# A change to a kernel

A Trainium2 kernel in raw Bass. Each change is traced through the code before it is run; then its result is given, and at the end why.

## The inputs

From the reference program:

~~~python
D_MODEL = 1024
BATCH = 1
SEQ = 512
DEPTH = 1
N_MEM = 256
D_MIX = D_MODEL
D_HYENA = D_MIX // 2
HYENA_GROUPS = 8
HYENA_ORDER = 2
D_MLSTM = D_MIX - D_HYENA
MLSTM_HEADS = 4
MLSTM_HEAD_DIM = D_MLSTM // MLSTM_HEADS
MLSTM_CHUNK = 64
FILTER_BANDS = 16
FILTER_EMB = 1 + 2 * FILTER_BANDS
FILTER_HIDDEN = 64
FILTER_DIRS = 2
FILTER_CH = HYENA_ORDER * FILTER_DIRS * D_HYENA
FILTER_OUT_SCALE = 0.05
DECAY_TARGET = 1e-2
SHORT_DECAY_PCT = 0.3
LONG_DECAY_PCT = 1.5
XATTN_HEADS = 4
XATTN_HEAD_DIM = D_MODEL // XATTN_HEADS
D_FF = 4 * D_MODEL
EPS = 1e-6
HY_COLS = (HYENA_ORDER + 1) * D_HYENA
ML_QK_COLS = 2 * D_MLSTM
ML_GATE_COLS = 4 * MLSTM_HEADS
D_IN_PROJ = HY_COLS + ML_QK_COLS + 2 * D_MLSTM + ML_GATE_COLS
CHUNK = 64
CONV_WIDTH = D_MODEL
CONV_GROUPS = 16
CONV_K = 3
LRU_WIDTH = D_MODEL
LRU_HEADS = 16
LRU_HEAD_DIM = LRU_WIDTH // LRU_HEADS
LRU_CONV_K = 4
LRU_C = 8.0
D_FF_2 = ((-(-8 * D_MODEL // 3)) + 255) // 256 * 256
RMS_EPS = 1e-6
def setup_inputs(seed=0):
    out = dict(first_inputs(seed))
    for name, value in second_inputs(seed + 1).items():
        if name != "x":
            out[name + "_2"] = value
    return out
def setup_inputs(seed=0):
    import zlib
    import numpy as np
    out = dict(_drawn_inputs(seed))
    spreads = {}
    factors = {'hy_filt_freq1': 8.0,
     'hy_filt_freq2': 8.0,
     'hy_norm_g': 4.124,
     'ml_conv_b': 4.245,
     'ml_norm_g': 3.862,
     'norm_x_g': 8.0,
     'norm_mem_g': 8.0,
     'norm_ff_g': 2.793,
     'lru_ba_2': 24.096,
     'lru_bx_2': 8.0,
     'gate_bias_2': 8.0,
     'ln2_g_2': 4.804}
    for name, (base, spread) in spreads.items():
        noise = np.random.default_rng([zlib.crc32(name.encode()), seed]).standard_normal(out[name].shape)
        drawn = base * np.exp(spread * noise) if base else spread * noise
        out[name] = jnp.asarray(drawn.astype(out[name].dtype))
    for name, factor in factors.items():
        out[name] = (out[name] * factor).astype(out[name].dtype)
    return out
~~~

## The kernel

This version passes the check below. Parts that the changes do not touch are left out, as marked.

~~~python
import math
from contextlib import ExitStack
import numpy as np
import concourse.bass as bass
from concourse import mybir
F32 = mybir.dt.float32
F32R = mybir.dt.float32r
ALU = mybir.AluOpType
ACT = mybir.ActivationFunctionType
AX = mybir.AxisListType
P = 128
T = 512
TT = T // P
HALF = T // 2
D = 1024
KT = D // P
MEM = 256
# ... lines 18 to 24 stand in the diff
S_GATE = S_SPEC + N_SPEC
S_QK = S_GATE + N_GATE
S_Z = S_QK + N_QK
S_HY = S_Z + N_Z
S_WOUT = S_HY + 2 * N_HY + N_KV
# ... lines 30 to 32 left out
S_IN = S_FF + N_FF
# ... lines 34 to 40 left out
K_BANKS = (3, 4, 3, 4, 3, 1, 3, 1)
E_GATE = 0
E_QK = E_GATE + N_GATE
E_Z = E_QK + N_QK
E_WOUT = E_Z + N_Z
E_WQ = E_WOUT + N_SQ
E_XO = E_WQ + N_SQ
E_FF = E_XO + N_SQ
E_IN = E_FF + N_FF
E_MG = E_IN
# ... lines 51 to 56 stand in the diff
FFN_CHUNKS = (8, 8, 6)
COLUMNS = (("mix_g", 8), ("tc0", 12), ("tc1", 12), ("tc2", 12), ("tcb", 12), ("qc0", 8), ("qc1", 8), ("qc2", 8),
           ("qcb", 8), ("gate_b", 4), ("x_g", 8), ("mem_g", 8), ("ff_g", 8), ("fin_g", 8), ("ln1_g", 8),
           ("ca0", 8), ("ca1", 8), ("ca2", 8), ("cb0", 8), ("cb1", 8), ("cb2", 8), ("cb3", 8), ("cbb", 8),
           ("ba", 8), ("bx", 8), ("lam", 8), ("gba", 8), ("gbb", 8), ("ln2_g", 8), ("fin2_g", 8),
           ("hy_g", 4), ("ml_g", 4), ("fb1", 1), ("fr1", 1), ("fb2", 1), ("fr2", 1), ("sgn", 1), ("rate", 16), ("gain2", 8))
# ... lines 63 to 67 left out
NCOL = 304
assert _n <= NCOL
KB = 1024
# ... lines 71 to 77 left out
        self.eng, self.sem, self.n, self.off = eng, sem, 0, 0
# ... lines 79 to 85 left out
class _ChainLoop:
    def __init__(self, chain, times, per):
        self.chain, self.times, self.per = chain, times, per
# ... lines 89 to 94 left out
    def __exit__(self, *exc):
# ... lines 96 to 99 left out
        c.n = self.n0 + self.per * self.times
        return self.cm.__exit__(*exc)
def build(nc, A, out):
    ctx = ExitStack()
    with ctx:
        def at(name, cols, offset, dt=F32):
            return nc.alloc_sbuf_tensor_at("m_" + name, [P, cols], dt, offset=SBUF0 + offset)
        def sem(name):
            return ctx.enter_context(nc.semaphore(name))
        raw = at("raw", RING * STRIP, 0)
        w_lo = at("w_lo", RING * STRIP, 0, F32R)
        w_hi = at("w_hi", RING * STRIP, 16 * KB, F32R)
        h = at("h", KT * T, 96 * KB)
        XH = at("XH", KT * T, 64 * KB, F32R)
        XL = at("XL", KT * T, 80 * KB, F32R)
        YH = at("YH", KT * T, 160 * KB + 128, F32R)
        YL = at("YL", KT * T, 176 * KB + 128, F32R)
        YM = at("YM", 4 * T, 32 * KB, F32R)
        x_in = at("x_in", KT * T, 136 * KB + 128)
        sqx = at("sqx", KT * T, 96 * KB)
        taps = [at("taps0", 16 * T // 2, 32 * KB, F32R), at("taps1", 12 * T, 96 * KB, F32R),
                at("taps2", 8 * T, 136 * KB + 128, F32R), at("taps3", 2 * T, 188 * KB + 128, F32R),
# ... lines 122 to 128 stand in the diff
        red = at("red", T, 179 * KB + 128)
        xs = at("xs", 2 * T, 184 * KB + 128)
        Hc = at("Hc", 2 * TT * T, 152 * KB + 128)
        Hs = at("Hs", 2 * TT * T, 168 * KB + 128)
        HB = at("HB", 2 * T, 184 * KB + 128)
        TM = at("TM", 16 * T, 96 * KB)
# ... lines 135 to 157 left out
        NH = at("NH", KT * MEM, 48 * KB, F32R)
        NL = at("NL", KT * MEM, 56 * KB, F32R)
        K = at("K", KT * MEM, 80 * KB)
        V = at("V", 2 * D, 152 * KB + 128)
        OL = at("OL", KT * T, 48 * KB, F32R)
        Q = at("Q", KT * T, 136 * KB)
        PR = at("PR", 2 * TT * MEM, 112 * KB)
        PT = at("PT", 4 * T, 120 * KB)
# ... lines 166 to 184 left out
        small = 192 * KB
        const = at("const", NCOL + 4 * P, small + 256)
        sums = at("sums", 16, small + 256 + (NCOL + 4 * P) * 4)
        ident = const[:, NCOL:NCOL + P]
        ones = const[:, NCOL + P:NCOL + 2 * P]
        tri = [const[:, NCOL + 2 * P:NCOL + 3 * P], const[:, NCOL + 3 * P:NCOL + 4 * P]]
        rstd = at("rstd", T, small + 7712)
# ... lines 192 to 197 stand in the diff
        def dcol(name, k):
            return const[:, bass.ds(k + COL[name], 1)]
        ps = ctx.enter_context(nc.psum_tensor("ps", [P, 8, T], F32))
        def tile(buf, k):
            return buf[:, k * T:(k + 1) * T]
        def tap_pair(half, k):
            n = k * 2 + half
            at0 = (0, 4, 10, 14, 15, 16)
            home = next(i for i in range(5) if n < at0[i + 1])
            return taps[home][:, (n - at0[home]) * 2 * T:(n - at0[home] + 1) * 2 * T]
        def tap(kind, half, k):
            return tap_pair(half, k)[:, kind * T:(kind + 1) * T]
        def dtile(buf, k):
            return buf[:, bass.ds(k * T, T)]
        def f(ap):
            return ap.bitcast(F32)
        landed = [sem(f"landed{i}") for i in range(RING)]
        hi_ready = sem("hi_ready")
        lo_ready = sem("lo_ready")
        pe_done = sem("pe_done")
# ... lines 218 to 229 left out
        achain = sem("achain")
        f_hid = sem("f_hid")
        f_arg = sem("f_arg")
        f_zero = sem("f_zero")
        f_neg = sem("f_neg")
# ... lines 235 to 245 left out
        spec_out = sem("spec_out")
        f_sin = sem("f_sin")
        f_tap = sem("f_tap")
# ... lines 249 to 254 stand in the diff
        norm_two = sem("norm_two")
        norm_rstd = sem("norm_rstd")
        x_ready = sem("x_ready")
# ... lines 258 to 342 left out
        def weights(n, tt=None):
# ... lines 344 to 350 left out
        def _(sp):
# ... lines 352 to 367 left out
            with sp.Fori(0, full) as i:
                for u in range(RING):
                    sp.wait_ge(pe_done, i * RING + u + 1)
# ... lines 371 to 373 left out
            for u in range(rest):
                n = RING + full * RING + u
                sp.wait_ge(pe_done, n - RING + 1)
# ... lines 377 to 382 left out
        def _(pool):
            def low(slot):
                for part in range(2):
                    c = slice(slot * STRIP + part * (STRIP // 2), slot * STRIP + (part + 1) * (STRIP // 2))
                    nc.gpsimd.tensor_tensor(w_lo[:, c], raw[:, c], f(w_hi[:, c]), ALU.subtract).then_inc(lo_ready, 1)
            def lows(first, end):
                full, rest = divmod(end - first, RING)
                if full:
                    with pool.Fori(0, full) as i:
                        for u in range(RING):
                            pool.wait_ge(hi_ready, i * RING + (first + u + 1))
# ... lines 394 to 397 left out
            def product_low(o, j):
                pool.wait_ge(q_hi, o * TT + j + 1)
                b = (j % 2) * 2
                nc.gpsimd.tensor_tensor(QL[:, 2 * j * T:(2 * j + 2) * T], qs[:, b * T:(b + 2) * T],
                                        f(QH[:, 2 * j * T:(2 * j + 2) * T]), ALU.subtract).then_inc(p_ready, 1)
# ... lines 403 to 414 left out
        def _(pe):
            def three(dst, slot, k, xh, xl, first, last):
                c = slice(slot * STRIP + k * P, slot * STRIP + (k + 1) * P)
                pe.matmul(dst, w_hi[:, c], xh, start=first, stop=False)
                pe.matmul(dst, w_hi[:, c], xl, start=False, stop=False)
                return pe.matmul(dst, w_lo[:, c], xh, start=False, stop=last)
            def strip(n, slot, bank, xh, xl, kt=KT, taken=None, needs=None, counts=None, width=T):
                pe.wait_ge(lo_ready, (n + 1) * 2)
                if taken is not None:
                    pe.wait_ge(evac, taken)
                if needs is not None:
                    pe.wait_ge(*needs)
                for k in range(kt):
                    if counts is not None:
                        pe.wait_ge(counts[0], counts[1] + (k + 1))
                    mm = three(ps[:, bank, 0:width], slot, k, xh[:, k * width:(k + 1) * width],
                               xl[:, k * width:(k + 1) * width], k == 0, k == kt - 1)
                mm.then_inc(pe_done, 1)
            def square(s_first, e_first, xh, xl, ready=None, second=None):
                for u in range(N_SQ):
                    strip(s_first + u, (s_first + u) % RING, u % 4, xh, xl, taken=e_first + u - 3,
# ... lines 436 to 438 left out
            def norm(n):
                pe.wait_ge(norm_sum, n)
                pe.matmul(ps[:, 7, :], ones, acc[:], start=True, stop=True).then_inc(norm_all, 1)
            def unit(q):
# ... lines 443 to 448 stand in the diff
                elif q == 2:
# ... lines 450 to 456 stand in the diff
                                   start=True, stop=not at_zero)
                    if at_zero:
                        pe.wait_ge(ld_skip, 16)
                        pe.matmul(ps[:, b, :], ident[0:1, :], skip[0:1, o * T:(o + 1) * T], start=False, stop=True)
                mm.then_inc(f_tap, 1)
            def vo_strip(n, units):
                i, slot = n % 4, n % RING
                pe.wait_ge(lo_ready, (n + 1) * 2)
                if n == 4:
                    pe.wait_ge(f_sd, 2)
                for tt in range(TT):
                    for kk in range(2):
# ... lines 469 to 471 left out
                        a = slice(k * T + tt * P, k * T + (tt + 1) * P)
                        c = slice(slot * STRIP + kk * T, slot * STRIP + (kk + 1) * T)
                        dst = ps[:, n // 4 * 4 + tt, :]
                        pe.matmul(dst, XH[:, a], w_hi[:, c], start=(k == 0), stop=False)
                        pe.matmul(dst, XL[:, a], w_hi[:, c], start=False, stop=False)
                        mm = pe.matmul(dst, XH[:, a], w_lo[:, c], start=False, stop=(k == KT - 1))
                    if tt == TT - 1:
                        mm.then_inc(pe_done, 1)
# ... lines 480 to 482 left out
            pe.matmul(ps[0:64, 4, :], feat[0:33, T:T + 64], feat[0:33, 0:T], start=True, stop=True).then_inc(f_hid, 1)
            vo_strip(0, {})
            pe.wait_ge(f_sin, 1)
            pe.matmul(ps[:, 5, :], feat[0:64, T + 64:T + 192], hid[0:64, :], start=True, stop=True).then_inc(f_hid, 1)
# ... lines 487 to 490 left out
            for tt in range(TT):
                mm = pe.matmul(ps[:, 6, tt:tt + 1], acc[:, tt * P:(tt + 1) * P], ones[:, 0:1], start=True, stop=True)
            mm.then_inc(x_cols, 1)
            vo_strip(3, {1: 0, 3: 1})
            vo_strip(4, {2: 2, 3: 3})
            vo_strip(5, {1: 4, 3: 5})
# ... lines 497 to 524 stand in the diff
                                      ident)
                return mm
            def z_turn(m):
                pe.wait_ge(z_conv, m + 1)
                if m:
                    pe.wait_ge(z_kept, m)
                else:
                    pe.wait_ge(vo_kept, N_VO)
                transposed(4, 0).then_inc(z_turned, 1)
            def blocks(first, end):
                for b in range(first, end):
                    m, k = divmod(b, KT)
                    n = S_Z + m
                    if k == 0:
                        pe.wait_ge(lo_ready, (n + 1) * 2)
# ... lines 540 to 542 left out
                    mm = three(ps[:, 3 - m % 2, :], n % RING, k, tile(XH, k), tile(XL, k), k == 0, k == KT - 1)
                    if k == KT - 1:
                        mm.then_inc(pe_done, 1)
            blocks(0, BLOCKS_FIRST)
            pe.wait_ge(g_rows, 1)
            for q, src in enumerate((gA, gE)):
                if q:
                    pe.wait_ge(g_em, 1)
                for d in range(2):
                    for tt in range(TT):
                        c = q * 32 + (d * TT + tt) * 4
                        mm = pe.transpose(ps[:, 7, c:c + 4], src[0:4, d * T + tt * P:d * T + (tt + 1) * P],
                                          ident[0:4, 0:4])
            mm.then_inc(g_cols, 1)
            pe.wait_ge(qk_free, N_QK + 2)
# ... lines 558 to 564 left out
            def outputs(unit):
# ... lines 566 to 571 left out
                for tt in range(TT):
                    js = range(tt, TT) if d else range(tt + 1)
                    for j in js:
                        v = (hd * TT + j) * (P + 1)
                        mm = pe.matmul(ps[:, 6 + tt // 2, (tt % 2) * 256:(tt % 2) * 256 + P + 1],
                                       weights(unit * TT + j, tt), VX[:, v:v + P + 1],
                                       start=(j == js[0]), stop=(j == js[-1]))
                mm.then_inc(m_out, 1)
# ... lines 580 to 594 left out
            def back(first, count0):
                for q in range(4):
# ... lines 597 to 599 left out
                    for tt in range(TT):
                        c = (first + q) * T + tt * P
                        mm = pe.transpose(ps[:, b, tt * P:(tt + 1) * P], TM[:, c:c + P], ident)
                    mm.then_inc(y_back, 1)
            def keys(i):
                n = K_STRIPS[i]
                pe.wait_ge(lo_ready, (n + 1) * 2)
                if i == 1:
                    pe.wait_ge(z_kept, N_Z)
# ... lines 609 to 612 left out
                for k in range(KT):
                    c = slice(k * MEM, (k + 1) * MEM)
                    mm = three(ps[:, K_BANKS[i], 0:MEM], n % RING, k, NH[:, c], NL[:, c],
                               k == 0, k == KT - 1)
                mm.then_inc(pe_done, 1)
            def values(i):
                n, b = V_STRIPS[i], i // 4 * 2
                pe.wait_ge(lo_ready, (n + 1) * 2)
                if i % 4 == 0:
                    pe.wait_ge(z_used, 14 + i // 4 * 2)
                for mt in range(2):
                    for kk in range(2):
# ... lines 625 to 629 left out
                        mm = pe.matmul(ps[:, b + mt, :], NH[:, a], w_lo[:, c], start=False, stop=(k == KT - 1))
                mm.then_inc(pe_done, 1)
            def forward(o, j):
                n = HY_STRIPS[o][j // 2]
                pe.wait_ge(lo_ready, (n + 1) * 2)
                for part in range(2):
# ... lines 636 to 642 left out
                    half = (part + j // 2) % 2
                    for k in range(2):
                        mm = three(ps[:, b, :], n % RING, (j % 2) * 4 + part * 2 + k,
                                   tile(ZH, k * 2 + half), tile(ZL, k * 2 + half), k == 0, k == 1)
                    mm.then_inc(pe_done if part and j % 2 else freq, 1)
            def inverse(o, j):
                n = HY_STRIPS[o][2 + j // 2]
                pe.wait_ge(lo_ready, (n + 1) * 2)
# ... lines 651 to 660 left out
                for part in range(2):
                    half = (part + j // 2) % 2
                    for k in range(2):
                        mm = three(ps[:, 4 + half * 2 + k, :], n % RING, (j % 2) * 4 + part * 2 + k,
                                   tile(QH, 2 * j + part), tile(QL, 2 * j + part), j == 0, j == 3)
                if j % 2:
                    mm.then_inc(pe_done, 1)
# ... lines 668 to 693 left out
            def wout_part(u, ks):
                for k in ks:
                    mm = three(ps[:, u % 4, :], (S_WOUT + u) % RING, k, tile(XH, k), tile(XL if k >= 4 else YM, k),
                               k == 4, k == 3)
                return mm
            for u in range(4):
                pe.wait_ge(lo_ready, (S_WOUT + u + 1) * 2)
# ... lines 701 to 706 left out
            for k in range(4):
                pe.wait_ge(mixed, 4 + k + 1)
                mm = wout_part(0, (k,))
            mm.then_inc(pe_done, 1)
            for u in range(1, N_SQ):
                if u >= 4:
                    pe.wait_ge(lo_ready, (S_WOUT + u + 1) * 2)
# ... lines 714 to 717 left out
            def scores(hd):
# ... lines 719 to 724 left out
                for tt in range(TT):
                    for dt in range(2):
                        c = 2 * hd + dt
                        mm = pe.matmul(ps[:, (1 - hd % 2) * 6 + tt // 2, (tt % 2) * MEM:(tt % 2 + 1) * MEM],
                                       Q[:, c * T + tt * P:c * T + (tt + 1) * P], K[:, c * MEM:(c + 1) * MEM],
                                       start=(dt == 0), stop=(dt == 1))
                    mm.then_inc(s_done, 1)
            def turned(hd):
# ... lines 733 to 735 left out
                for mt in range(2):
                    for tt in range(TT):
                        c = (hd % 2) * TT * MEM + tt * MEM + mt * P
                        mm = pe.transpose(ps[:, 2 + mt, tt * P:(tt + 1) * P], PR[:, c:c + P], ident)
                mm.then_inc(s_t, 1)
            def attended(hd):
# ... lines 742 to 744 left out
                for dt in range(2):
                    for mt in range(2):
                        c = mt * D + (2 * hd + dt) * P
                        mm = pe.matmul(ps[:, 4 + dt, :], V[:, c:c + P], tile(PT, hd % 2 * 2 + mt),
                                       start=(mt == 0), stop=(mt == 1))
                    mm.then_inc(s_o, 1)
# ... lines 751 to 763 left out
            def ff_up(c, i):
                for u in range(4):
                    first = isinstance(c, int) and i == 0 and u == 0
                    strip(c * 16 + i * 4 + (S_FF + u), (S_FF + u) % RING, u, YH, YL,
                          taken=c * 16 + i * 4 + (E_FF + u - 3), counts=(x_ready, 2 * KT) if first else None)
                    if first:
                        norm(3)
            def ff_down(c):
                with pe.Fori(0, 2) as i:
                    for u in range(4):
                        strip(c * 16 + i * 4 + (S_FF + 8 + u), (S_FF + u) % RING, u, FH, FL,
                              taken=c * 16 + i * 4 + (E_FF + 8 + u - 3), counts=(hidden, c * 8) if u == 0 else None)
# ... lines 776 to 782 left out
            def in_turn(i):
                for v in range(2):
                    mt = i * 2 + v
                    first = isinstance(mt, int) and mt == 0
                    for w in range(5):
                        n = v * 6 + w
                        if first:
                            taken, needs = E_IN + w - 3 if w < 4 else None, None
                        else:
                            taken, needs = None, (in_free[w], mt)
                        strip(i * 12 + (S_IN + n), (S_IN + n) % RING, w, XH, XL, taken=taken, needs=needs,
                              counts=(x_ready, 3 * KT) if first and w == 0 else None)
                        if first and w == 0:
                            norm(4)
                            pe.matmul(ps[:, 6, :], ones, e0[:], start=True, stop=True).then_inc(norm_two, 1)
                    n = v * 6 + 5
                    pe.wait_ge(lo_ready, (i * 12 + (S_IN + n + 1)) * 2)
# ... lines 800 to 802 left out
                    for g in range(2):
                        mm = three(ps[:, 5 + g, :], (S_IN + n) % RING, g, uH[:], uL[:], True, True)
                    mm.then_inc(pe_done, 1)
# ... lines 806 to 810 left out
            with pe.Fori(0, KT) as m:
                for u, (xh, xl) in enumerate(((XH, XL), (AH, AL), (XH, XL), (BH, BL))):
                    strip(m * 4 + (S_MG + u), (S_MG + u) % RING, u, xh, xl, taken=m * 4 + (E_MG + u - 3),
                          needs={1: (a_ready, KT), 3: (b_ready, KT)}.get(u))
# ... lines 815 to 834 left out
        def _(act):
            def high(n, slot, count):
                act.wait_ge(landed[slot], count * 16)
                c = slice(slot * STRIP, (slot + 1) * STRIP)
                act.activation(w_hi[:, c], raw[:, c], ACT.Copy).then_inc(hi_ready, 1)
            def ahead(n):
                m = n + 3
                if m < N_STRIPS:
                    high(m, m % RING, m // RING + 1)
# ... lines 844 to 846 left out
            def root(n, dst=rstd):
                act.wait_ge(norm_inv, n + 1)
                c = slice(0, MEM if n == 0 else T)
                act.activation(dst[:, c], s0[:, c], ACT.Sqrt).then_inc(norm_rstd, 1)
# ... lines 851 to 854 left out
            def tiles_out(r, s, e, gain, dh, first=0, second=None):
                for u in range(KT):
# ... lines 857 to 859 left out
                    if dh is not None:
                        act.activation(tile(dh, u), tile(h, u), ACT.Copy, scale=gain(u)).then_inc(x_high, 1)
# ... lines 862 to 864 left out
                    if second is not None:
                        if u:
                            act.wait_ge(summed_two, u)
                        act.activation(e1[:], tile(h, u), ACT.Square, scale=second(u)).then_inc(squared_two, 1)
            act.dma_start(feat[0:64, :], A["feat"]).then_inc(ld_feat, 16)
# ... lines 870 to 872 left out
            act.dma_start(decay[:], A["decay"]).then_inc(ld_decay, 16)
            def x_highs(i):
                act.wait_ge(ld_x[i], 16)
                for k in (2 * i, 2 * i + 1):
                    act.activation(tile(XH, k), tile(x_in, k), ACT.Copy, scale=col("mix_g", k)).then_inc(f_xh, 1)
            def x_squares(i):
# ... lines 879 to 886 stand in the diff
            x_highs(1)
            high(1, 1, 1)
            x_highs(2)
            x_highs(3)
            act.wait_ge(f_arg, 1)
            act.activation(hid[0:64, :], red[0:64, :], ACT.Sin).then_inc(f_sin, 1)
# ... lines 893 to 897 left out
            ahead(0)
            act.wait_ge(f_arg, 2)
            act.activation(hid[0:64, :], red[0:64, :], ACT.Sin).then_inc(f_sin, 1)
# ... lines 901 to 907 stand in the diff
            ahead(2)
            unit_high(0)
            ahead(3)
            unit_high(1)
            def tokens(dst, at0):
                return dst[:, at0:].rearrange("p (h t c) -> p h t c", h=4, t=TT)
# ... lines 914 to 917 left out
            for tt in range(TT):
                act.activation(tokens(VX, 0)[:, :, tt, 0:P], heads(tt), ACT.Copy, scale=misc[:, 76 + tt:77 + tt]
# ... lines 920 to 931 left out
            for tt in range(TT):
                act.activation(tokens(TM, 12 * T)[:, :, tt, :], heads(4 + tt), ACT.Sigmoid,
                               scale=misc[:, 76 + tt:77 + tt]).then_inc(vo_kept, 1)
# ... lines 935 to 942 stand in the diff
                        ins = act.activation(dst, ps[:, (s % 2) * 4 + part * 2 + o, :], ACT.Copy)
                        if o == 1 and (part == 1 or s == 4):
                            ins.then_inc(spec_out, 1)
                        else:
                            ins.then_inc(achain, 1)
            def memory_highs(first, end):
                for k in range(first, end):
                    c = slice(k * MEM, (k + 1) * MEM)
                    act.wait_ge(mem_n, k + 1)
                    act.activation(NH[:, c], memf[:, c], ACT.Copy).then_inc(mem_high, 1)
# ... lines 953 to 962 left out
            act.activation(misc[:, 8:16], misc[:, 0:8], ACT.Exp, scale=-1.0).then_inc(sp_exp, 1)
# ... lines 964 to 972 left out
            act.activation(gX[0:4, :], gX[0:4, :], ACT.Exp, scale=-1.0).then_inc(g_exp, 1)
# ... lines 974 to 978 left out
            act.activation(gE[0:4, :], gE[0:4, :], ACT.Exp, scale=-1.0).then_inc(g_em, 1)
# ... lines 980 to 982 left out
            def keep(m):
                act.wait_ge(z_turned, m + 1)
                act.activation(tile(TM, m), ps[:, 4, :], ACT.Copy).then_inc(z_kept, 1)
# ... lines 986 to 997 left out
            for n in range(STEPS):
# ... lines 999 to 1004 left out
                act.activation(e, ps[:, 5, causal(n)], ACT.Relu, bias=misc[:, c:c + 1], scale=-1.0).then_inc(m_arg, 1)
                act.wait_ge(m_arg, n + 1)
                act.activation(e, e, ACT.Exp, scale=-1.0).then_inc(m_exp, 1)
# ... lines 1008 to 1014 left out
            def z_highs(o, k):
                act.wait_ge(z_sum, 2 * o + k + 1)
                c = slice(2 * k * T, (2 * k + 2) * T)
                act.activation(ZH[:, c], qs[:, c], ACT.Copy).then_inc(z_high, 1)
# ... lines 1019 to 1041 left out
            def evens(o):
                act.wait_ge(pe_done, HY_STRIPS[o][3] + 1)
                for k in range(2):
                    act.activation(tile(ftmp, k), ps[:, 4 + k, :], ACT.Copy).then_inc(i_even, 1)
# ... lines 1046 to 1104 left out
            for q in range(4):
# ... lines 1106 to 1109 left out
                act.activation(XH[:, q * T + HALF:(q + 1) * T], ps[:, b, T - 1:HALF - 1:-1], ACT.Copy,
                               scale=col("hy_g", q)).then_inc(mix_hi, 1)
# ... lines 1112 to 1126 left out
            for hd in range(4):
# ... lines 1128 to 1131 left out
                act.activation(PT[:, c], ps[:, 2:4, :].rearrange("p a b -> p (a b)"), ACT.Copy).then_inc(s_tcopy, 1)
# ... lines 1133 to 1139 left out
            def lru_turn(mt):
# ... lines 1141 to 1151 left out
                act.activation(uH[:], t2[1][:], ACT.Copy).then_inc(u_high, 1)
                act.wait_ge(a_in, mt + 1)
                act.activation(atap[:], pA[:, 2:T + 2], ACT.Copy, scale=col("ca2", mt)).then_inc(a_tap, 1)
                ahead(n + 3)
                act.wait_ge(a_full, mt + 1)
                act.activation(tile(AH, mt), yA[:], ACT.Copy).then_inc(a_high, 1)
                ahead(n + 4)
                act.wait_ge(pe_done, n + 6)
                act.activation(t2[6][:], ps[:, 5, :], ACT.Sigmoid, bias=col("ba", mt)).then_inc(achain, 1)
                act.activation(t2[7][:], ps[:, 6, :], ACT.Sigmoid, bias=col("bx", mt)).then_inc(gates_free, 1)
                ahead(n + 5)
                act.wait_ge(gates_free, mt + 1)
                act.activation(t2[8][:], t2[6][:], ACT.Exp, scale=col("rate", mt)).then_inc(lru_a, 1)
                act.activation(t2[10][:], t2[6][:], ACT.Tanh, scale=col("rate", 8 + mt)).then_inc(achain, 1)
# ... lines 1166 to 1200 left out
        def _(dve):
            ch = Chain(dve, dchain)
            def split(dh, dl, src, scale, done, n_done=1):
                ch.add(dve.tensor_scalar(dh, src, scale, None, ALU.mult))
                ch.sync()
                dve.scalar_tensor_tensor(dl, src, scale, f(dh), ALU.mult, ALU.subtract).then_inc(done, 1)
            def norm_start(n):
                dve.wait_ge(norm_all, n + 1)
# ... lines 1209 to 1220 left out
            C2 = float(np.float32(np.round((TWO_PI - C1) * 2 ** 22) / 2 ** 22))
            C3 = TWO_PI - C1 - C2
            MAGIC = 1.5 * 2 ** 23
            def argument(n):
                dve.wait_ge(f_hid, n + 1)
                rows_ = slice(0, (64, P)[n])
                a, r = s0[rows_, :], s1[rows_, :]
                ch.sync()
                ch.add(dve.tensor_scalar(a, ps[rows_, 4 + n, :], col(("fb1", "fb2")[n], 0, rows_.stop),
                                         col(("fr1", "fr2")[n], 0, rows_.stop), ALU.add, ALU.mult))
# ... lines 1231 to 1233 left out
                ch.add(dve.tensor_scalar(r, r, MAGIC, None, ALU.subtract))
# ... lines 1235 to 1239 left out
                    dve.wait_ge(f_sin, 1)
                dve.tensor_scalar(red[rows_, :], a, 3.1415925, -3.1415925, ALU.min, ALU.max).then_inc(f_arg, 1)
            def x_low(k):
# ... lines 1243 to 1261 stand in the diff
            x_low(1)
            argument(0)
            for k in range(2, KT):
# ... lines 1265 to 1271 left out
            dve.tensor_tensor(acc[:], sqx[:, 0:T], sqx[:, T:2 * T], ALU.add).then_inc(norm_sum, 1)
            dve.wait_ge(x_cols, 1)
            ch.add(dve.tensor_scalar(misc[:, 68:72], ps[:, 6, 0:TT], 1.0 / D, EPS, ALU.mult, ALU.add))
# ... lines 1275 to 1284 stand in the diff
                              ).then_inc(mem_sum, 1)
            dve.wait_ge(norm_all, 1)
            dve.tensor_scalar(s1[:, 0:MEM], ps[:, 4, 0:MEM], 1.0 / D, EPS, ALU.mult, ALU.add).then_inc(n_read, 1)
            dve.wait_ge(norm_all, 2)
# ... lines 1289 to 1293 left out
            for k in range(KT):
                c = slice(k * MEM, (k + 1) * MEM)
                dve.scalar_tensor_tensor(memf[:, c], memf[:, c], col("mem_g", k), s1[:, MEM:2 * MEM],
                                         ALU.mult, ALU.mult).then_inc(mem_n, 1)
            for k in range(KT):
                c = slice(k * MEM, (k + 1) * MEM)
                dve.wait_ge(mem_high, k + 1)
                dve.tensor_tensor(NL[:, c], memf[:, c], f(NH[:, c]), ALU.subtract).then_inc(mem_ready, 1)
# ... lines 1302 to 1331 left out
            dve.wait_ge(pe_done, S_SPEC + N_SPEC)
# ... lines 1333 to 1388 left out
            def z_convolved(m):
# ... lines 1390 to 1403 left out
                dve.scalar_tensor_tensor(cbuf[:, HALF:T], pbuf[:, T + 1:HALF + 1:-1], col("tc2", m),
                                         cbuf[:, 2 * T - 1:T + HALF - 1:-1], ALU.mult, ALU.add).then_inc(z_conv, 1)
            dve.wait_ge(conv, N_QK)
            dve.wait_ge(qk_free, N_QK + 2)
# ... lines 1408 to 1475 left out
            def z_lows(o, k):
                dve.wait_ge(z_high, 2 * o + k + 1)
                c = slice(2 * k * T, (2 * k + 2) * T)
                dve.tensor_tensor(ZL[:, c], qs[:, c], f(ZH[:, c]), ALU.subtract).then_inc(z_ready, 1)
# ... lines 1480 to 1500 left out
            def mlstm_lows():
                for q in range(4):
                    dve.wait_ge(y_back, q + 1)
                    dve.wait_ge(mix_hi, q + 1)
                    dve.scalar_tensor_tensor(tile(XL, 4 + q), ps[:, 6 + q % 2, :], col("ml_g", q), f(tile(XH, 4 + q)),
                                             ALU.mult, ALU.subtract).then_inc(mixed, 1)
# ... lines 1507 to 1680 left out
            for u in range(KT):
# ... lines 1682 to 1686 left out
                dve.scalar_tensor_tensor(tile(XL, u), tile(h, u), col("gain2", u), f(tile(XH, u)),
                                         ALU.mult, ALU.subtract).then_inc(x_ready, 1)
# ... lines 1689 to 1698 left out
            dve.wait_ge(norm_all, 5)
# ... lines 1700 to 1712 left out
            for mt in range(KT):
# ... lines 1714 to 1728 left out
                dve.tensor_tensor(uL[:], t2[1][:], f(uH[:]), ALU.subtract).then_inc(u_pair, 1)
# ... lines 1730 to 1748 left out
                dve.tensor_tensor(tile(AL, mt), yA[:], f(tile(AH, mt)), ALU.subtract).then_inc(a_ready, 1)
# ... lines 1750 to 1823 left out
            dve.sem_inc(norm_sum, 1)
            norm(6, 7)
            for k in range(KT):
# ... lines 1827 to 1838 stand in the diff
    z_sin[:, 0] = np.where(np.arange(HALF) % 2 == 0, 1.0, -1.0)
    weight = np.full((T, 1), 1.0 / T)
    weight[0] = 0.5 / T
    inverse = (z_cos.T * weight, z_sin.T * weight)
# ... lines 1843 to 1850 stand in the diff
    spec, order = pack(spec), pack(order)
    t = np.linspace(0.0, 1.0, T, dtype=np.float32)[:, None]
    w = np.float32(2 * math.pi / T) * np.arange(T, dtype=np.float32)[:, None]
    bands = np.linspace(1e-4, 15, 16, dtype=np.float32)[None, :]
    arg = (bands * w).astype(np.float32).astype(np.float64)
    feat = np.concatenate([t, np.cos(arg), -np.sin(arg)], axis=1).astype(np.float32)
# ... lines 1857 to 1863 stand in the diff
    x = {k: np.asarray(v) for k, v in inputs.items()}
    x = {k: (v[0] if v.ndim > 1 else v) for k, v in x.items()}
    spec, order, feat, decay = _tables()
    def strips(w, kt=8):
        k, n = w.shape
        s = w.reshape(k // P, P, n // P, P).transpose(2, 1, 0, 3).reshape(n // P, P, k)
        if k < STRIP:
            s = np.concatenate([s, np.zeros((n // P, P, STRIP - k), w.dtype)], axis=2)
        return s
    def pairs(w):
        halves = [w[:, c:c + T] for c in (0, T)]
        return np.stack([np.concatenate([s[2 * i * P:(2 * i + 1) * P], s[(2 * i + 1) * P:(2 * i + 2) * P]], axis=1)
                         for s in halves for i in range(4)])
    w_in = x["w_in"]
    gates = np.zeros((D, P), np.float32)
    for at, g in ((0, 1), (32, 3), (64, 0), (96, 2)):
        gates[:, at:at + 4] = w_in[:, 3584 + 4 * g:3584 + 4 * g + 4]
    keys = strips(x["xa_wk"])
    parts = [pairs(w_in[:, 2560:3584]), spec, strips(gates), strips(w_in[:, 1536:2560]), strips(w_in[:, 0:1536]),
             order[0:1], keys[0:4], order[1:4], keys[4:8], order, pairs(x["xa_wv"]),
# ... lines 1884 to 1894 left out
    parts.append(np.stack([ga, woa, gb, wob], axis=1).reshape(-1, P, STRIP))
    parts.append(strips(x["w_o_2"]))
    gate, up = strips(x["w_ffn_gate_2"]), strips(x["w_ffn_up_2"])
    both = np.stack([gate, up], axis=1)
    at = 0
# ... lines 1900 to 1959 left out
~~~

## The check

Each version is built for the chip and then run in the instruction-level simulator with its race detector on. The run must end, and the outputs must be finite and agree with the reference within bounds. A version can fail by a data race, a semaphore race, a deadlock, NaN or inf, wrong values, a read of memory that it has not written, or a refusal by the build. The simulator fills memory that was never written with NaN and refuses most reads of bytes that still belong to an earlier tile. The race detector takes semaphore waits and drains, with what follows from them, as order. Queue order serves between TensorE's matmuls and transposes, except in the row-tile case below; on another engine it does not order a compute instruction's write after an earlier compute instruction's read, whatever the distance. It also counts as data races, when nothing orders them, two engines on one PSUM bank and 32-partition quadrant, reads included; two matmuls from different row tiles of one tiling mode into one bank and quadrant; and two Pool instructions in which different Q7 cores both read or both write the same 16 partitions, the cores being counted from each operand's start partition. A wait on an engine's compute instruction covers its earlier compute instructions. Most reads of SBUF or PSUM bytes last written under another tensor's name are refused, padding included.

## Change 1, to the kernel above

~~~diff
--- before.py
+++ after.py
@@ -18,7 +18,7 @@
 EPS = 1e-6
 RING = 4
 STRIP = 8 * P
-N_VO, N_SPEC, N_GATE, N_QK, N_Z, N_HY = 8, 5, 1, 8, 12, 4
+N_VO, N_SPEC, N_GATE, N_QK, N_Z, N_HY = 8, 3, 1, 8, 12, 4
 N_KV, N_SQ, N_FF, N_IN, N_MG, N_FFN = 16, 8, 64, 48, 32, 68
 S_VO = 0
 S_SPEC = S_VO + N_VO
@@ -51,6 +51,7 @@
 E_WO2 = E_MG + N_MG
 E_FFN = E_WO2 + N_SQ
 UNITS = 2 * (T // P)
+UNIT_TILE = (0, 2, 1, 3)
 STEPS = 4 * 2 * TT
 BLOCKS = N_Z * KT
 BLOCKS_FIRST = 2 * KT
@@ -122,7 +123,9 @@
                 at("taps4", 2 * T, 192 * KB + 3584, F32R)]
         w3 = at("w3", 2 * T, 152 * KB + 128)
         decay = at("decay", TT * T, 156 * KB + 128)
-        sd = [at(f"sd{i}", 2 * T, (164 + 4 * i) * KB + 128) for i in range(2)]
+        sd_a = at("sd_a", 2 * T, 164 * KB + 128)
+        odds = [at("odd0", 2 * T, 168 * KB + 128), at("odd1", 2 * T, 176 * KB + 128)]
+        evens_ = [at("even0", 2 * T, 180 * KB + 128), at("even1", 2 * T, 184 * KB + 128)]
         hid = at("hid", T, 172 * KB + 128)
         hneg = at("hneg", T, 174 * KB + 128)
         feat = at("feat", T + 192, 176 * KB + 128)
@@ -192,6 +195,7 @@
         s0 = at("s0", T, small + 9760)
         s1 = at("s1", T, small + 11808)
         acc = at("acc", T, small + 13856)
+        coef = at("coef", 2 * P, small + 13856, F32R)
         misc = at("misc", 80, small + 15904)
         def col(name, k=0, rows=P):
             return const[0:rows, COL[name] + k:COL[name] + k + 1]
@@ -249,6 +253,9 @@
         f_sd = sem("f_sd")
         f_hi = sem("f_hi")
         f_pair = sem("f_pair")
+        f_fold = sem("f_fold")
+        coef_in = sem("coef_in")
+        spec_mid = sem("spec_mid")
         norm_sum = sem("norm_sum")
         norm_all = sem("norm_all")
         norm_inv = sem("norm_inv")
@@ -443,6 +450,7 @@
                 b = (4, 6, 0, 2, 0, 2, 0, 2)[q]
                 if q == 0:
                     pe.wait_ge(f_neg, 1)
+                    pe.wait_ge(f_zero, 2)
                     pe.wait_ge(ld_w3, 16)
                 elif q == 1:
                     pe.wait_ge(c_inv, 1)
@@ -450,7 +458,7 @@
                     pe.wait_ge(vo_kept, TT)
                 elif q >= 4:
                     pe.wait_ge(f_sd, q - 1)
-                o, tt = divmod(q, TT)
+                o, tt = q // TT, UNIT_TILE[q % TT]
                 for part, side in enumerate((hid, hneg)):
                     at_zero = part == 0 and tt == 0
                     mm = pe.matmul(ps[:, b + part, :], side[:, tt * P:(tt + 1) * P], w3[:, o * T:(o + 1) * T],
@@ -497,28 +505,38 @@
             vo_strip(6, {1: 6, 3: 7})
             vo_strip(7, {})
             pe.wait_ge(f_pair, UNITS)
-            for s in range(N_SPEC):
-                n = S_SPEC + s
-                pe.wait_ge(lo_ready, (n + 1) * 2)
+            for s in range(5):
+                n, odd = S_SPEC + s // 2, s in (2, 3)
+                if s % 2 == 0:
+                    pe.wait_ge(lo_ready, (n + 1) * 2)
                 if s == 1:
                     pe.wait_ge(n_read, 2)
                 if s >= 2:
                     pe.wait_ge(spec_out, s - 1)
-                for part in range(2 if s < 4 else 1):
+                for part in ((0, 1), (1, 0), (0, 1), (0, 1), (0,))[s]:
+                    edge = part == 0 and s in (1, 2, 3)
+                    if s == 1 and edge:
+                        pe.wait_ge(coef_in, 2)
                     for o in range(2):
-                        for k in range(TT):
-                            mm = three(ps[:, (s % 2) * 4 + part * 2 + o, :], n % RING, part * TT + k,
-                                       tap(part, 0, o * TT + k), tap(part, 1, o * TT + k), k == 0, k == TT - 1)
+                        dst = ps[:, (s % 2) * 4 + part * 2 + o, :]
+                        for k in range(2):
+                            u = 2 * (2 * o + k) + (odd if part == 0 else not odd)
+                            mm = three(dst, n % RING, ((s % 2) * 2 + part) * 2 + k, tap(part, 0, u), tap(part, 1, u),
+                                       k == 0, k == 1 and not edge)
+                        if edge:
+                            c, u = slice((s > 1) * P, ((s > 1) + 1) * P), 4 * o + (s == 1)
+                            for half in range(2):
+                                mm = pe.matmul(dst, coef[0:1, c], tap(0, half, u)[0:1, :], start=False, stop=half == 1)
                     if s == 0 and part == 0:
                         pe.wait_ge(vo_kept, N_VO)
                         pe.wait_ge(mem_sum, 1)
                         pe.matmul(ps[:, 4, 0:MEM], ones, s0[:, 0:MEM], start=True, stop=True).then_inc(norm_all, 1)
                         pe.matmul(ps[:, 5, :], ones, acc[:], start=True, stop=True).then_inc(norm_all, 1)
-                mm.then_inc(pe_done, 1)
+                mm.then_inc(spec_mid if s in (0, 2) else pe_done, 1)
             strip(S_GATE, S_GATE % RING, 2, XH, XL)
             for u in range(N_QK):
                 strip(S_QK + u, (S_QK + u) % RING, (u + 3) % 4, XH, XL,
-                      taken=E_GATE + u - 2 if u >= 3 else None, needs=(spec_out, N_SPEC) if u in (1, 2) else None)
+                      taken=E_GATE + u - 2 if u >= 3 else None, needs=(spec_out, 5) if u in (1, 2) else None)
             def transposed(bank, b):
                 for tt in range(TT):
                     mm = pe.transpose(ps[:, bank, tt * P:(tt + 1) * P], cbuf[:, b * T + tt * P:b * T + (tt + 1) * P],
@@ -879,8 +897,8 @@
                 c = slice(2 * i * T, (2 * i + 2) * T)
                 act.activation(sqx[:, c], x_in[:, c], ACT.Square).then_inc(x_sq, 1)
             def unit_high(q):
-                act.wait_ge(f_sd, q + 1)
-                act.activation(tap_pair(0, q), sd[q % 2][:], ACT.Copy).then_inc(f_hi, 1)
+                act.wait_ge(f_fold, q + 1)
+                act.activation(tap_pair(0, q), (evens_, odds)[q % 2][q // 2 % 2][:], ACT.Copy).then_inc(f_hi, 1)
             act.wait_ge(ld_const, 16)
             x_highs(0)
             high(0, 0, 1)
@@ -901,7 +919,7 @@
             act.activation(hid[64:P, 1:T], red[64:P, 1:T], ACT.Sin).then_inc(f_sin, 1)
             act.wait_ge(f_zero, 1)
             act.wait_ge(f_sin, 3)
-            act.activation(hneg[:], hid[:], ACT.Copy, scale=col("sgn")).then_inc(f_neg, 1)
+            act.activation(hneg[:, 1:T], hid[:, 1:T], ACT.Copy, scale=col("sgn")).then_inc(f_neg, 1)
             ahead(1)
             act.wait_ge(c_inv, 1)
             act.activation(misc[:, 76:80], misc[:, 72:76], ACT.Sqrt).then_inc(c_root, 1)
@@ -935,8 +953,17 @@
             act.wait_ge(ld_mem, 16)
             act.activation(mem_sq[:], memf[:], ACT.Square).then_inc(mem_sqr, 1)
             def spectrum(s):
-                ahead(S_SPEC + s)
-                act.wait_ge(pe_done, S_SPEC + s + 1)
+                if s % 2 == 0:
+                    ahead(S_SPEC + s // 2)
+                if s == 0:
+                    act.wait_ge(norm_all, 2)
+                    for i in range(2):
+                        act.activation(coef[0:1, i * P:(i + 1) * P], ones[0:1, :], ACT.Copy, scale=1.0 - 0.5 * i
+                                       ).then_inc(coef_in, 1)
+                if s in (0, 2):
+                    act.wait_ge(spec_mid, s // 2 + 1)
+                else:
+                    act.wait_ge(pe_done, S_SPEC + (s + 1) // 2 + (s == 4))
                 for part in range(2 if s < 4 else 1):
                     for o in range(2):
                         dst = HB[:, o * T:(o + 1) * T] if s == 4 else tile((Hc, Hs)[part], o * TT + s)
@@ -1243,19 +1270,32 @@
                 dve.wait_ge(f_xh, k + 1)
                 dve.scalar_tensor_tensor(tile(XL, k), tile(x_in, k), col("mix_g", k), f(tile(XH, k)),
                                          ALU.mult, ALU.subtract).then_inc(x_ready, 1)
-            def sum_and_difference(q):
+            def damped(q):
+                pair = q // 2
                 dve.wait_ge(f_tap, q + 1)
-                if q >= 2:
-                    dve.wait_ge(f_pair, q - 1)
+                if q % 2 == 0 and pair:
+                    dve.wait_ge(f_fold, 2 * pair)
+                if q % 2 and pair >= 2:
+                    dve.wait_ge(f_pair, 2 * pair - 2)
                 b = (4, 6, 0, 2, 0, 2, 0, 2)[q]
-                dec = tile(decay, q % TT).rearrange("p (a c) -> p a c", a=1).to_broadcast([P, 2, T])
-                dve.tensor_tensor(sd[q % 2][:].rearrange("p (a c) -> p a c", a=2), ps[:, b:b + 2, :], dec, ALU.mult
+                dst = odds[pair % 2] if q % 2 else sd_a
+                dec = tile(decay, UNIT_TILE[q % TT]).rearrange("p (a c) -> p a c", a=1).to_broadcast([P, 2, T])
+                dve.tensor_tensor(dst[:].rearrange("p (a c) -> p a c", a=2), ps[:, b:b + 2, :], dec, ALU.mult
                                   ).then_inc(f_sd, 1)
-                dve.wait_ge(f_sd, q + 1)
+            def folded(pair):
+                dve.wait_ge(f_sd, 2 * pair + 2)
+                if pair >= 2:
+                    dve.wait_ge(f_pair, 2 * pair - 3)
+                odd = odds[pair % 2]
+                dve.tensor_tensor(evens_[pair % 2][:], sd_a[:], odd[:], ALU.add).then_inc(f_fold, 1)
+                dve.wait_ge(f_fold, 2 * pair + 1)
+                dve.tensor_tensor(odd[:], sd_a[:], odd[:], ALU.subtract).then_inc(f_fold, 1)
             def unit_low(q):
                 dve.wait_ge(f_hi, q + 1)
-                dve.tensor_tensor(tap_pair(1, q), sd[q % 2][:], f(tap_pair(0, q)), ALU.subtract).then_inc(f_pair, 1)
+                dve.tensor_tensor(tap_pair(1, q), (evens_, odds)[q % 2][q // 2 % 2][:], f(tap_pair(0, q)), ALU.subtract
+                                  ).then_inc(f_pair, 1)
             dve.memset(hid[64:P, 0:1], 0.0).then_inc(f_zero, 1)
+            dve.memset(hneg[:, 0:1], 0.0).then_inc(f_zero, 1)
             ch.add(dve.memset(VX[:].rearrange("p (a c) -> p a c", c=P + 1)[:, :, P:P + 1], 1.0))
             dve.wait_ge(ld_const, 16)
             x_low(0)
@@ -1275,10 +1315,14 @@
             ch.sync()
             dve.reciprocal(misc[:, 72:76], misc[:, 68:72]).then_inc(c_inv, 1)
             dve.wait_ge(ld_decay, 16)
-            for q in range(UNITS):
-                sum_and_difference(q)
-                if q:
-                    unit_low(q - 1)
+            for pair in range(UNITS // 2):
+                damped(2 * pair)
+                damped(2 * pair + 1)
+                if pair:
+                    unit_low(2 * pair - 2)
+                    unit_low(2 * pair - 1)
+                folded(pair)
+            unit_low(UNITS - 2)
             unit_low(UNITS - 1)
             dve.wait_ge(mem_sqr, 1)
             dve.tensor_reduce(s0[:, 0:MEM], mem_sq[:].rearrange("p (k m) -> p m k", k=KT), AX.X, ALU.add
@@ -1827,12 +1871,14 @@
                 dve.scalar_tensor_tensor(tile(h, k), tile(h, k), col("fin2_g", k), rstd[:], ALU.mult, ALU.mult
                                          ).then_inc(y_final, 1)
 def _tables():
-    n = np.arange(T)[:, None]
-    k = np.concatenate([np.arange(0, T, 2), np.arange(1, T, 2)])[None, :]
+    n = np.arange(HALF)[:, None]
+    k = np.concatenate([np.arange(0, T, 4), np.arange(2, T, 4), np.arange(1, T, 2)])[None, :]
     ang = 2 * np.pi * ((n * k) % (2 * T)) / (2 * T)
     cos, sin = np.cos(ang), np.sin(ang)
+    cos[0] = np.where(k[0] % 2 == 1, 0.5, np.where(k[0] % 4 == 2, 0.0, 1.0))
+    sin[0] = np.where(k[0] % 2 == 1, 2.0 - k[0] % 4, 0.0)
     cos_nyq = cos.copy()
-    cos_nyq[:, 0] = np.where(np.arange(T) % 2 == 0, 1.0, -1.0)
+    cos_nyq[:, 0] = np.where(np.arange(HALF) % 2 == 0, 1.0, -1.0)
     m = 2 * np.arange(HALF)[:, None] + 1
     ang = 2 * np.pi * ((m * k) % (4 * T)) / (4 * T)
     z_cos, z_sin = np.cos(ang), np.sin(ang)
@@ -1843,8 +1889,8 @@
     def blk(mat, r, c):
         return mat[r * P:(r + 1) * P, c * P:(c + 1) * P]
     zero = np.zeros((P, P))
-    spec = [[blk(cos, k_, s) for k_ in range(TT)] + [blk(sin, k_, s) for k_ in range(TT)] for s in range(TT)]
-    spec.append([blk(cos_nyq, k_, 0) for k_ in range(TT)] + [zero] * TT)
+    spec = [[blk(part, k_, s) for s in pair for part in (cos, sin) for k_ in range(2)] for pair in ((0, 1), (2, 3))]
+    spec.append([blk(cos_nyq, k_, 0) for k_ in range(2)] + [zero] * 6)
     order = [[blk(part, t_, j) for j in pair for part in (z_cos, z_sin) for t_ in range(2)] for pair in ((0, 1), (2, 3))]
     order += [[blk(part, j, t_) for j in pair for part in inverse for t_ in range(2)] for pair in ((0, 1), (2, 3))]
     pack = lambda strips: np.stack([np.concatenate(s, axis=1) for s in strips]).astype(np.float32)
@@ -1857,7 +1903,8 @@
     ends = [math.log(1e-2) / x for x in (1.5, 0.3)]
     deltas = np.linspace(ends[0], ends[1], T, dtype=np.float32)
     decay = np.exp(-(t * np.abs(deltas)[None, :]).astype(np.float64)).astype(np.float32)
-    return spec, order, feat, decay
+    times = np.concatenate([np.arange(HALF + 1), np.arange(T - 1, HALF, -1)])
+    return spec, order, feat[times], decay[times]
 def kernel(**inputs):
     import concourse.bacc as _bacc
     from concourse.bass_utils import run_bass_kernel_spmd as _run
~~~

### Trace

1. Diff by hunk.
 - `N_SPEC` goes 5→3, which moves every later `S_*`. `UNIT_TILE` is new.
 - SBUF: `sd` becomes `sd_a` (164K), `odds` (168K, 176K) and `evens_` (180K, 184K), 4 KiB each, all +128. `coef` is laid on `acc`.
 - Semaphores `f_fold`, `coef_in`, `spec_mid`.
 - PE `unit`: wait on `f_zero` 2, tile by `UNIT_TILE`.
 - PE spectrum: five passes over three strips, edge matmuls; the `needs` count becomes 5.
 - ACT: `unit_high` source, `hneg[:, 1:T]`, `spectrum` waits and `coef` writes.
 - DVE: `damped`, `folded`, `unit_low`, memset of `hneg` column 0, new loop.
 - Host: `_tables` rows folded, frequencies reordered, `feat` and `decay` permuted.

2. Strip counting. `S_SPEC`=8, so `S_GATE`=11. Passes s=0,1 use strip 8, s=2,3 strip 9, s=4 strip 10. `mm.then_inc(spec_mid if s in (0, 2) else pe_done, 1)` gives `pe_done` 9, 10, 11 at s=1, 3, 4: one per strip. ACT waits `spec_mid` 1 and 2 for s=0, 2; `S_SPEC + (s + 1) // 2 + (s == 4)` gives 9, 10, 11 for s=1, 3, 4. `dve.wait_ge(pe_done, S_SPEC + N_SPEC)` is 11 and still means the end. `spec_out` still rises five times, and `(spec_out, 5)` matches. `ahead(8)`, `ahead(9)`, `ahead(10)` take highs 11, 12, 13. Other strip tables are partly left out; the printed ones are symbolic.

3. Can the spectrum deadlock? `spectrum(0)` runs high 11 (needs strip 7), then waits `norm_all` 2. PE issues those two matmuls inside s=0 after `vo_kept` and `mem_sum`; the ACT work for both precedes. At s=1 PE waits `coef_in` 2, which ACT increments before waiting `spec_mid` 1. `spectrum(2)` needs high 12, thus strip 8, which s=1 ends without `spec_out`. s=2 needs `spec_out` 1, s=3 needs 2, s=4 needs 3; high 13 needs strip 9, done at s=3. Each is met by an earlier item.

4. Spectrum banks. s=0 fills 0-3, s=1 fills 4-7, s=2 0-3, s=3 4-7, s=4 0-1. The norm results in 4 and 5 are protected by `pe.wait_ge(n_read, 2)`. Reuse of 0-3 at s=2 follows `spec_out` 1, posted on the last copy of s=0. The gate strip's bank 2 was read in `spectrum(2)`, which s=4 already awaited.

5. DVE buffers by hand.
 - Pair 0: `damped(0)` to `sd_a`, `damped(1)` to odd0, `folded(0)` waits `f_sd` 2, adds into even0, waits `f_fold` 1, subtracts in place.
 - Pair 1: `damped(2)` waits `f_fold` 2 before overwriting `sd_a`; `damped(3)` writes odd1; `unit_low(0)`, `unit_low(1)` wait `f_hi` 1, 2; `folded(1)` writes even1.
 - Pair 2: `damped(5)` rewrites odd0 after `f_pair` 2, and `folded(2)` rewrites even0 after `f_pair` 1.
 - Pair 3: odd1 waits `f_pair` 4, even1 waits `f_pair` 3, the increment of `unit_low(2)`.
 ACT's reads of those buffers precede through `f_hi`. The Trainium skill warns that DVE program order does not make a read after write safe; here each has a semaphore wait.

6. Does the later `f_fold` stop the producers? `unit_high(0)` now needs units 0 and 1, both inside `vo_strip(3)`, whose high is `ahead(0)`. `unit_high(2)` needs unit 3 in strip 4; `unit_high(4)` unit 5 in strip 5; `unit_high(6)` unit 7 in strip 6. Highs 4, 5, 6 come from `ahead(1)`, `ahead(2)`, `ahead(3)`, all before `unit_high(1)`. PE unit 7 waits `f_sd` 6, that is `damped(5)`, which needs only `f_hi` 2. Lines 920 to 931 are left out, but strips up to 6 complete without later unit highs, so their order there closes no cycle through these waits.

7. Aliases. odd1 (176K-180K) lies on `feat` (to 178.75K) and part of `red` (179K-181K); even0 lies on the rest of `red`. Is anything still reading those? The first writes follow `f_tap` 4 and 2. PE's last printed `feat` matmul precedes the taps, and TensorE completes matmuls in order; `red`'s last Sin precedes `f_neg`, which unit 0 awaits. even1 lies on `xs` and later `HB`. No printed line uses `xs`; lines 135 to 157, with some placements (`skip`, `memf`, `mem_sq`), are left out, so that remains unproved. `Hc`, `Hs` and `HB` are written only after PE passed `f_pair` 8, so DVE and ACT reads are over. `hid` and `hneg` keep 172K-176K and are disjoint from odd0 (168K-172K).

8. `coef` on `acc`. Both span small+13856; `coef` is 1024 bytes. PE reads `acc` in the second norm matmul, whose `norm_all` 2 ACT awaits before writing. ACT writes all 256 columns on partition 0, exactly what `coef[0:1, c]` reads. The operand is F32R, the same as the taps, with K=1 at partition 0. Values 1.0 and 0.5 are exact. It continues the accumulation with `start=False` and ends with stop at half 1; TensorE order serves in the bank, and the skip matmul has the same K=1 form on a full-width output. The next `acc` write is not printed; the visible uses are much later norms.

9. `hneg`. DVE writes column 0, ACT columns 1 to 511; PE waits both `f_neg` 1 and `f_zero` 2 before reading. ACT's `f_zero` 1 is the `hid` memset, the first increment from the same engine. `hid[:, 1:T]` needs no column 0.

10. Fold order. `times` puts 0..255 in tiles 0, 1; tile 2 is 256, 511..385; tile 3 is 384..257. Row r of tile 2 is 512-r, and row r of tile 3 is 384-r = 512-(128+r). `UNIT_TILE` makes the pairs (0,2) and (1,3). Cosine at 512-n is (-1)^k times that at n, sine the opposite. So even k takes sums for cosine and differences for sine, odd k the reverse: `odd if part == 0 else not odd`, with `odd` true for s=2, 3, where the new columns are odd k.

11. Row 0 pairs time 0 with 256.
 - k≡0 mod 4 needs x0+x256: sum row, coefficient 1.
 - k≡2 needs x0-x256: table 0, edge `coef` 1.0 times unit 4o+1, the difference.
 - Odd cosine needs x0: 0.5 of the difference from the table plus 0.5 of the sum, unit 4o.
 - Odd sine needs ±x256; the sum gives d0+d256, and is d0 zero? `dve.memset(hneg[:, 0:1], 0.0)` makes it zero, and skip is added to part 0 only. The sign `2.0 - k % 4` is +1, -1.
 - Even sine is 0.

12. Packing and other tables. Block `((s % 2) * 2 + part) * 2 + k` matches s, then part, then k_. Strip 10 holds two Nyquist blocks and six zeros; (-1)^n has the same parity at 512-n. The z tables use the same `k`, frequency 0 stays column 0, blocks 0, 1 stay even and 2, 3 odd, matching `half = (part + j // 2) % 2`. `decay[times]` is read with `UNIT_TILE`; time 0 stays column 0 for skip.

13. Weighing. No printed line yields a fault. The riskiest new access is the reuse of the odd and even buffers, on `feat` and `red` first; it closes on `dve.wait_ge(f_tap, q + 1)` and then on the `f_pair` waits. The remaining doubt is the unprinted placements near 180K-188K and unprinted strip tables. The forecast is a pass.

Verdict before the run: it passes the check (chance of passing: 82 in 100).

### Result

The version passed the check.

## Why change 1 passed

A near version failed with a data race:

~~~text
PsumBankConflict: PSUM bank conflict (core 0): PE WRITE(ps) and the earlier Activation READ(ps) both use PSUM bank 0, partitions 0-31, and nothing orders them: the earlier instruction is Activation instruction #83 and engine PE is only synchronized with Activation instructions through #82.
Prior Instruction I-5610 : ACT Activation wait:S[pe_done]>=11 out=[dt.float32@m_HB_79_set:[[1024, 128], [1, 512]]] in=[dt.float32@ps_set:[[4096, 128], [1, 512]], 0, 1, 0] func=ActivationFunctionType.Copy  update:S[achain]++1
[cut]
~~~

From that version to this one:

~~~diff
--- before.py
+++ after.py
@@ -537,5 +537,5 @@
             for u in range(N_QK):
                 strip(S_QK + u, (S_QK + u) % RING, (u + 3) % 4, XH, XL,
-                      taken=E_GATE + u - 2 if u >= 3 else None, needs=(spec_out, N_SPEC) if u in (1, 2) else None)
+                      taken=E_GATE + u - 2 if u >= 3 else None, needs=(spec_out, 5) if u in (1, 2) else None)
             def transposed(bank, b):
                 for tt in range(TT):
~~~

The place most easily broken is the reuse of PSUM banks 0 and 1 by the QK strips. Their bank is `(u + 3) % 4`, so u=1 writes bank 0 and u=2 bank 1. The last spectrum pass, s=4, puts its two results in those banks, and ACT copies them to `HB`. `spec_out` rises once per pass, on the o=1 copy, so the s=4 copies are covered only at 5.

Before the change `needs=(spec_out, N_SPEC)` meant 5, since `N_SPEC` was 5. Now three strips carry five passes and `N_SPEC` is 3. The near version kept the name, so it waited for 3, a count PE had already awaited before s=4 through `pe.wait_ge(spec_out, s - 1)`. Nothing then ordered u=1 after the s=4 copy.

The message names that access: ACT waits `pe_done` >= 11, reads bank 0 into `m_HB`, and PE's write is unordered against it. The literal 5 closes both banks.

The deciding rule is the check's, as the message applies it: two engines on one PSUM bank and quadrant need an order, reads included. The Trainium skill's PSUM page likewise says that such an overlap raises an error on the chip. A chip run of the near version: not run.

The trace in hindsight. The forecast was right. Step 2 decided it: "one per strip" for `pe_done`, `spec_out` rising five times, and `(spec_out, 5)` matching. It did not say which banks that wait protects. Step 4 lists s=4 in banks 0 and 1 and checks the gate strip's bank 2, but does not follow u=1 and u=2 into banks 0 and 1. Step 13 ranks the odd and even buffers as riskiest; the near version's run shows how thin the closing of the QK wait was.

Steps 2, 6, 7 and 8 rested partly on left-out lines: other strip tables, ACT's order, placements near 180K to 188K, and the next write of `acc`. The pass settles those doubts for the simulator, not for a chip.

To carry over. When a change makes one weight strip serve several passes, check every wait that used the strip count as a pass count, and follow it to the PSUM banks whose last reader it covers.
